# A change to a kernel

A Trainium2 kernel in raw Bass. Each change is traced through the code before it is run; then its result is given, and at the end why.

## The inputs

From the reference program:

~~~python
D_MODEL = 1024
BATCH = 1
SEQ = 256
DEPTH = 1
GRID_W = 64
CTX_LEN = 256
M_HEADS = 8
M_QK_DIM = 64
M_V_DIM = 128
M_QK = M_HEADS * M_QK_DIM
M_V = M_HEADS * M_V_DIM
M_CHUNK = 64
H_HEADS = 8
H_K_DIM = 128
H_V_DIM = 128
H_K = H_HEADS * H_K_DIM
H_V = H_HEADS * H_V_DIM
H_CHUNK = 16
FFN_HIDDEN = 2816
N_MOD = 9
EPS = 1e-6
PROJ_SIZES = (M_QK, M_QK, M_V, M_V, 2 * M_HEADS, 2 * M_HEADS,
              H_K, 2 * H_K, H_V, H_V, D_MODEL, D_MODEL)
DEPTH_2 = 2
D_FF = 2816
NSA_HEADS = 8
NSA_GROUPS = 2
NSA_HPG = NSA_HEADS // NSA_GROUPS
NSA_DH = 64
CMP_BLOCK = 32
CMP_STRIDE = 16
CMP_HIDDEN = 256
SEL_BLOCK = 64
SEL_TOPN = 16
WINDOW = 512
Q_BLOCK = 64
GLA_HEADS = 4
GLA_DK = 128
GLA_DV = 256
GLA_RANK = 16
GLA_TAU = 16.0
GLA_CHUNK = 64
REL_BUCKETS = 32
REL_MAX_DIST = 1024
NEG = -1e30
D_IN = sum(W_IN_SPLITS)
_drawn_inputs = setup_inputs
def setup_inputs(seed=0):
    out = dict(first_inputs(seed))
    for name, value in second_inputs(seed + 1).items():
        if name != "x":
            out[name + "_2"] = value
    return out
def setup_inputs(seed=0):
    import zlib
    import numpy as np
    out = dict(_drawn_inputs(seed))
    spreads = {}
    factors = {'mlstm_norm': 4.247,
     'hgrn_lb_logits': 5.844,
     'hgrn_norm': 2.743,
     'cmp_pos_k_2': 4.309,
     'gla_a_b_2': 2.905,
     'ffn2_norm': 3.015}
    for name, (base, spread) in spreads.items():
        noise = np.random.default_rng([zlib.crc32(name.encode()), seed]).standard_normal(out[name].shape)
        drawn = base * np.exp(spread * noise) if base else spread * noise
        out[name] = jnp.asarray(drawn.astype(out[name].dtype))
    for name, factor in factors.items():
        out[name] = (out[name] * factor).astype(out[name].dtype)
    return out
~~~

## The kernel

This version passes the check below. Parts that the changes do not touch are left out, as marked.

~~~python
import math
import numpy as np
import concourse.bass as bass
from concourse import mybir
from contextlib import ExitStack
F32 = mybir.dt.float32
F32R = mybir.dt.float32r
I32 = mybir.dt.int32
ALU = mybir.AluOpType
ACT = mybir.ActivationFunctionType
AX = mybir.AxisListType
P = 128
D = 1024
KD = D // P
S = 256
ST = S // P
F = 2816
FT = F // P
N = 512
CW = 4
# ... lines 21 to 27 stand in the diff
        def sb(name, shape, dt=F32):
            return ctx.enter_context(nc.sbuf_tensor(name, shape, dt))
        def sem(name):
            return ctx.enter_context(nc.semaphore(name))
        ring = sb("ring", [P, SLOTS, CW, N])
        xT = sb("xT", [P, KD, 2 * S])
        ARENA = 26 * 1024
# ... lines 35 to 37 left out
        def parts(name, at, *shape):
            return nc.alloc_sbuf_tensor_at(name, [P, *shape], F32R, offset=at)
        ring_r = parts("ring_parts", FIRST, SLOTS, CW, N)
        xT_r = parts("xT_parts", AT_XT, KD, 2 * S)
        X = sb("X", [P, 2 * ST, D])
        xn = sb("xn", [P, 2, D])
        ident = sb("ident", [P, P])
# ... lines 45 to 51 stand in the diff
        ss = sb("ss", [P, 2, 4])
        var = sb("var", [P, 4])
        sd = sb("sd", [P, 4])
        spare = sb("spare", [P, 1])
# ... lines 56 to 62 stand in the diff
            v = arena[0:parts, at:at + size]
            if len(shape) == 2:
                return v.rearrange("p (a b) -> p a b", b=shape[1])
            if len(shape) == 3:
# ... lines 67 to 73 stand in the diff
        xTl_r = parts("xT_low_parts", AT_ARENA + 4 * 13312, KD, 2 * S)
        high = parts("ring_high", AT_ARENA + 4 * 17408, SLOTS, CW * N)
        AT_XN = AT_ARENA + 4 * ARENA + 4 * 2 * ST * D
# ... lines 77 to 84 left out
        def x_low(nt, k, t_, parts=False):
# ... lines 86 to 88 left out
        H = 8
        wg = room(ARENA - KD * P, KD, P)
# ... lines 91 to 107 left out
        lf = room(15376, 4, 2 * S)
# ... lines 109 to 120 left out
        bF = sb("bF", [P, 33])
# ... lines 122 to 125 left out
        lbl = sb("lbl", [P, 2, 2, H])
# ... lines 127 to 131 left out
        gains2 = sb("gains2", [P, 6, KD])
# ... lines 133 to 162 left out
        pair = [ctx.enter_context(nc.psum_tensor(f"pair{i}", [P, 2, N], F32)) for i in range(4)]
        bank = [pair[i // 2][:, i % 2, :] for i in range(8)]
        acc, trb, misc = bank[0:4], bank[4:6], bank[6:8]
        loaded = [sem(f"chunk_loaded{i}") for i in range(SLOTS)]
        read = [sem(f"chunk_read{i}") for i in range(SLOTS)]
# ... lines 168 to 183 left out
        consts = sem("consts_loaded")
        more_consts = sem("more_consts_loaded")
        acc_full = sem("acc_full")
        evac = [sem(f"evacuated{i}") for i in range(4)]
# ... lines 188 to 193 stand in the diff
        resid = sem("residual_updated")
        squares = sem("squares_of_half_summed")
        var_done = sem("first_half_squares_kept")
# ... lines 197 to 255 left out
        NCH = t["stream"].shape[0]
        block = ctx.enter_context(nc.Block())
        class Count:
            def __init__(self):
                self.block = 0
# ... lines 261 to 271 stand in the diff
            order = []
            for f in range(FT):
                order.append(("up", f))
# ... lines 275 to 279 left out
        def up(v, i, per):
            return v if i is None else v + i * per
        @block.sync
# ... lines 283 to 290 stand in the diff
            for n in range(turns * SLOTS, NCH):
                sp.wait_ge(read[n % SLOTS], n // SLOTS)
                sp.dma_start(ring[:, n % SLOTS], t["stream"][n]).then_inc(loaded[n % SLOTS], 16)
        @block.tensor
        def _(pe):
            c = Count()
            owed = []
            def mm(o, l, r, start, stop, inc=None):
                m = pe.matmul(o, l, r, start=start, stop=stop)
                if inc is not None:
                    m.then_inc(inc, 1)
                elif owed:
                    m.then_inc(owed.pop(), 1)
            def chunk_wait(n, i=None, per=0):
                pe.wait_ge(loaded[n % SLOTS], up(16 * (n // SLOTS + 1), i, 16 * per))
            def bank_wait(n, i=None, per=0):
                if n >= 4:
                    pe.wait_ge(evac[n % 4], up(n // 4, i, per))
# ... lines 309 to 314 left out
            def group_tile(n, ch, first, last, lhs, width, rows=P, i=None, cper=0, nper=0):
                bank_wait(n, i, nper)
                for k in range(KD):
                    if first and k % CW == 0:
                        chunk_wait(ch + k // CW, i, cper)
                    inc = None
                    if k == KD - 1:
                        inc = acc_full
                    elif last and k == CW - 1:
                        inc = read[ch % SLOTS]
                    mm(acc[n % 4][0:rows, 0:width], lhs(k), ring[:, (ch + k // CW) % SLOTS, k % CW, 0:width],
# ... lines 326 to 373 stand in the diff
                        if h == 0:
                            pe.wait_ge(rstd_done, c.rstd + t_ + 1)
                        for j in range(4):
# ... lines 377 to 379 left out
                            if owed and j == 0:
                                m.then_inc(owed.pop(), 1)
# ... lines 382 to 388 left out
            def ffn(nt):
                block_chunk.append(c.chunk)
                T = nt * P
                settled()
                def weights(j, i, width):
                    slot = (c.chunk + j) % SLOTS
                    at = slice(i * width, (i + 1) * width)
                    return ring_r[:, slot].rearrange("p a b -> p (a b)")[:, at], high[:, slot, at]
                def up_tile(j, f):
# ... lines 398 to 400 left out
                    for q in range(4):
                        part, half = divmod(q, 2) if f == 0 else divmod(q, 2)[::-1]
                        if f == 0 and half == 0:
                            pe.wait_ge(x_split, c.split - (0 if part else nt))
                        o = pair[f % 2][:, half, :]
                        for k in range(4 * part, 4 * part + 4):
                            wl, wh = weights(j, 2 * k + half, P)
                            last = half == 1 and k == KD - 1
                            inc = (up4_full if nt == 4 else up_full) if last else None
# ... lines 410 to 421 left out
                def down_tile(j, i):
# ... lines 423 to 428 left out
                    for f, t_, n in passes:
                        gh, gl = (gh4[:, f % 2, :], gl4[:, f % 2, :]) if nt == 4 else (gh2[:, f % 4, :], gl2[:, f % 4, :])
                        if nt == 4 and f == 0 and n == 1 and t_ == 0:
                            pe.wait_ge(prod4_done, c.f + FT)
                        wl, wh = weights(j, 2 * (f % 2) + n, N)
                        ts_ = slice(t_ * P, (t_ + 1) * P)
                        inc = None
                        if f == FT - 1:
                            inc = dn_full
                        elif n == 1 and t_ == nt - 1:
                            inc = g4_read if nt == 4 else g_read
                        mm3(down_bank(nt, t_, n), gh[:, ts_], gl[:, ts_], wl, wh, f == 0, f == FT - 1, inc)
# ... lines 441 to 446 stand in the diff
                c.block += 1
            def down(nt, kt, src):
                for n in range(2):
                    for k in range(kt):
                        q = n * kt + k
                        ch = c.chunk + q // CW
                        if q % CW == 0:
                            chunk_wait(ch)
                        for t_ in range(nt):
                            if k == 0:
                                bank_wait(c.acc + t_)
                            inc = None
                            if k == kt - 1:
                                inc = acc_full
                            elif q % CW == CW - 1 and t_ == nt - 1:
                                inc = read[ch % SLOTS]
                            mm(acc[(c.acc + t_) % 4][:, :], src[:, k, t_ * P:(t_ + 1) * P],
                               ring[:, ch % SLOTS, q % CW, :], k == 0, k == kt - 1, inc)
                            if k == kt - 1 and q % CW == CW - 1 and t_ == nt - 1:
                                owed.append(read[ch % SLOTS])
# ... lines 467 to 473 stand in the diff
                    for n, t_ in enumerate(tiles):
                        group_tile(c.acc, c.chunk, n == 0, n == len(tiles) - 1,
                                   lambda k: src[:, k, t_ * P:(t_ + 1) * P], width)
# ... lines 477 to 484 left out
            def dense_features(lo, hi, jobs=(0, 1, 2, 3), rows=P):
                for m, j in enumerate(jobs):
                    bank_wait(c.acc)
                    last = m == len(jobs) - 1
                    for k in range(KD):
                        if m == 0 and k % CW == 0:
                            chunk_wait(c.chunk + k // CW)
                        inc = acc_full if k == KD - 1 else read[c.chunk % SLOTS] if last and k == CW - 1 else None
# ... lines 493 to 495 left out
                    c.acc += 1
                owed.append(read[(c.chunk + 1) % SLOTS])
                c.chunk += 2
# ... lines 499 to 505 stand in the diff
                        m.then_inc(tr_full, 1)
                        c.tr += 1
                pe.wait_ge(tr_out, c.tr)
# ... lines 509 to 682 left out
                def turn(h):
                    pe.wait_ge(ns_w, c.ns + h + 1)
                    if c.ns + h:
                        pe.wait_ge(ns_pa, c.ns + h)
                        pe.wait_ge(ns_pb, c.ns + h)
                    L = Lb[:, h % 2, :]
                    for kind in range(2):
                        for u in range(3):
                            o = kind * 384 + u * P
                            pe.transpose(trb[kind][:, u * P:(u + 1) * P], L[:, o:o + P], ident[:, :])
                    for tt in range(2):
                        m = pe.transpose(trb[tt][0:15, 384:N], L[:, 768 + 16 * tt:783 + 16 * tt], ident[:, :])
                    m.then_inc(ns_t, 1)
# ... lines 696 to 720 left out
            def layer():
# ... lines 722 to 753 left out
                pe.wait_ge(attn_done, c.at)
# ... lines 755 to 789 left out
        def _(act):
            c = Count()
            def step(ins):
                c.seq += 1
                ins.then_inc(act_seq, 1)
# ... lines 795 to 824 stand in the diff
                        act.wait_ge(resid, c.resid - 2 * nt + q + 1)
                    elif source == "products":
                        m = c.acc - 4 + q
                        act.wait_ge(evac[m % 4], m // 4 + 1)
# ... lines 829 to 833 left out
                    if n:
                        c.sd += 1
                        act.wait_ge(var_done, c.sd)
                        act.wait_ge(squares, c.squares)
                        act.activation(sd[:, t_:t_ + 1], ss[:, 1, t_:t_ + 1], ACT.Sqrt,
# ... lines 839 to 844 stand in the diff
                    act.wait_ge(x_turned, c.turned)
                    a, b = a_of(t_), b_of(t_)
# ... lines 847 to 852 left out
            def split(b, j):
                ch = block_chunk[b] + j
                act.wait_ge(loaded[ch % SLOTS], 16 * (ch // SLOTS + 1))
                act.activation(high[:, ch % SLOTS, :],
                               ring[:, ch % SLOTS].rearrange("p a b -> p (a b)"), ACT.Copy).then_inc(high_ready, 1)
            def ffn(nt, then_ffn=False):
                def hidden_high(f):
# ... lines 860 to 862 left out
                    act.activation(gh4[:, f % 2, :], gT[:, f, :], ACT.Copy).then_inc(gh4_done, 1)
                def gate_wide(f):
# ... lines 865 to 867 left out
                    act.activation(sil4[:, f % 2, :], pair[f % 2][:, 0, :], ACT.Silu).then_inc(sil4_done, 1)
                def cross_copy(f):
                    act.wait_ge(up_full, c.f + f + 1)
                    if f >= 2:
                        act.wait_ge(both_done, c.f + f - 1)
                    act.activation(cross[:, f % 2, :, :], pair[f % 2][:, :, S:2 * S], ACT.Copy).then_inc(cross_done, 1)
                def gate(f):
                    act.wait_ge(both_done, c.f + f + 1)
                    if f >= 2:
                        act.wait_ge(g_done, c.f + f - 1)
                    act.activation(sil2[:, f % 2, :], both[:, f % 2, 0, :], ACT.Silu).then_inc(sil_done, 1)
                def ahead(j):
                    if j + 3 < BLOCK:
                        split(c.block, j + 3)
                    elif then_ffn and j + 3 < BLOCK + 2:
                        split(c.block + 1, j + 3 - BLOCK)
                split(c.block, 2)
                for j, (what, i) in enumerate(ffn_order(nt)):
# ... lines 886 to 891 stand in the diff
                            sqrt_table()
                    elif nt == 4:
                        if 2 * i + 2 < FT:
                            hidden_high(2 * i + 2)
# ... lines 896 to 909 stand in the diff
                if nt == 2:
                    c.f += FT
                c.block += 1
                c.resid += 2 * nt
            def mlstm():
# ... lines 915 to 918 left out
                for j in range(4):
                    act.wait_ge(acc_full, c.acc + 1)
                    act.activation(km[:, j, :], acc[c.acc % 4][:, :], ACT.Identity,
                                   bias=bF[:, 4 + j:5 + j]).then_inc(evac[c.acc % 4], 1)
# ... lines 923 to 928 left out
                act.activation(lfr[:, 0:S], lfr[:, 0:S], ACT.Exp, scale=-1.0).then_inc(em_done, 1)
# ... lines 930 to 948 left out
            def lower_bounds():
                act.wait_ge(lb_step, 1)
                act.activation(lbl[:, :, :, :], lbl[:, :, :, :], ACT.Exp).then_inc(lb_step, 1)
# ... lines 952 to 1064 left out
            def layer(l):
# ... lines 1066 to 1076 left out
                for x in range(2):
                    act.wait_ge(acc_full, c.acc + 1)
                    act.activation(hid[:, x, :, 0:30],
                                   acc[c.acc % 4][:, 0:64].rearrange("p (a b) -> p a b", b=32)[:, :, 0:30],
                                   ACT.Silu).then_inc(evac[c.acc % 4], 1)
# ... lines 1082 to 1084 left out
                for g in range(2):
                    for t_ in range(2):
                        act.wait_ge(acc_full, c.acc + 1)
                        act.activation(gm2[:, t_, g * N:(g + 1) * N], acc[c.acc % 4][:, :],
                                       ACT.Sigmoid).then_inc(evac[c.acc % 4], 1)
# ... lines 1090 to 1093 left out
                for j in range(4):
                    act.wait_ge(acc_full, c.acc + 1)
                    act.activation(kh[:, j, 0:S], acc[c.acc % 4][:, 0:S], ACT.Copy).then_inc(evac[c.acc % 4], 1)
# ... lines 1097 to 1101 left out
                def take(dst, n, func=ACT.Copy):
                    act.wait_ge(acc_full, c.acc + 1)
                    g, t_ = divmod(n, 2)
                    act.activation(dst[:, t_, g * N:(g + 1) * N], acc[c.acc % 4][:, :],
                                   func).then_inc(evac[c.acc % 4], 1)
# ... lines 1107 to 1118 left out
                split(c.block, 0)
                split(c.block, 1)
                norm(2, "products", lambda t_: gains2[:, 3 * l + 2, :], lambda t_: None, 2)
# ... lines 1122 to 1132 stand in the diff
            hgrn()
            norm(2, "residual", lambda t_: normA[:, 4, :], lambda t_: modT[:, 32:40, 0], 2)
            ffn(2, True)
# ... lines 1136 to 1141 left out
        def _(dve):
            c = Count()
            def step(ins):
# ... lines 1145 to 1186 stand in the diff
                    dve.tensor_scalar(var[:, t_:t_ + 1], ss[:, 0, t_:t_ + 1], EPS, None,
                                      ALU.add).then_inc(var_done, 1)
                c.squares += 2 * nt
                for t_ in range(nt):
                    c.sd += 1
# ... lines 1192 to 1201 stand in the diff
                    dve.wait_ge(x_whole, c.turned + q + 1)
                    high_, whole = xT_r[:, ks, t_ * P:(t_ + 1) * P], x_low(split, ks, t_)
                    step(dve.tensor_copy(high_, whole))
                    dve.tensor_tensor(out=x_low(split, ks, t_, True), in0=whole, in1=high_,
                                      op=ALU.subtract).then_inc(x_split, 1)
                c.turned += 2 * nt
            def low(b, j):
                slot = (block_chunk[b] + j) % SLOTS
                dve.wait_ge(high_ready, b * BLOCK + j + 1)
                w = ring[:, slot].rearrange("p a b -> p (a b)")
                dve.tensor_tensor(out=ring_r[:, slot].rearrange("p a b -> p (a b)"), in0=w, in1=high[:, slot, :],
                                  op=ALU.subtract).then_inc(low_ready, 1)
            def ffn(nt, update, then_ffn=False):
# ... lines 1215 to 1218 left out
                def ahead(j):
                    if j + 3 < BLOCK:
                        low(c.block, j + 3)
                    elif then_ffn and j + 3 < BLOCK + 2:
                        low(c.block + 1, j + 3 - BLOCK)
# ... lines 1224 to 1231 left out
                def both_sum(f):
                    dve.wait_ge(cross_done, c.f + f + 1)
                    dve.tensor_tensor(out=both[:, f % 2, :, :], in0=pair[f % 2][:, :, 0:S], in1=cross[:, f % 2, :, :],
                                      op=ALU.add).then_inc(both_done, 1)
                def product(f):
                    dve.wait_ge(sil_done, c.f + f + 1)
                    fstep(dve.tensor_tensor(out=gf[:, f % 2, :], in0=sil2[:, f % 2, :], in1=both[:, f % 2, 1, :],
                                            op=ALU.mult))
                    if f >= 4:
                        dve.wait_ge(g_read, c.dn + f - 3)
                    fstep(dve.tensor_copy(gh2[:, f % 4, :], gf[:, f % 2, :]))
                    dve.tensor_tensor(out=gl2[:, f % 4, :], in0=gf[:, f % 2, :], in1=gh2[:, f % 4, :],
                                      op=ALU.subtract).then_inc(g_done, 1)
                low(c.block, 2)
                for j, (what, i) in enumerate(ffn_order(nt)):
# ... lines 1247 to 1252 stand in the diff
                    elif nt == 4:
                        if 2 * i + 2 < FT:
                            hidden_low(2 * i + 2)
# ... lines 1256 to 1265 stand in the diff
                        ahead(j)
                    else:
                        ahead(j)
# ... lines 1269 to 1277 left out
            def gated(slot_of):
                def update(t_, n, src, out_of):
# ... lines 1280 to 1285 left out
                    else:
                        ins.then_inc(evac[out_of % 4], 1)
                        dve.wait_ge(evac[out_of % 4], out_of // 4 + 1)
# ... lines 1289 to 1291 left out
            def evacuate(dst, fn):
                dve.wait_ge(acc_full, c.acc + 1)
                fn(dst, acc[c.acc % 4]).then_inc(evac[c.acc % 4], 1)
                c.acc += 1
            def mlstm():
# ... lines 1297 to 1308 left out
                dve.wait_ge(acc_full, c.acc + 1)
                b = acc[c.acc % 4]
                dve.tensor_scalar(igr, b[0:40, :], bF[0:40, 32:33], None, ALU.add)
                dve.tensor_scalar(zr, b[64:104, :], bF[64:104, 32:33], None,
                                  ALU.add).then_inc(evac[c.acc % 4], 1)
# ... lines 1314 to 1426 left out
            def lower_bounds():
                m = den[:, :, :].rearrange("p a b -> p (a b)")
                dve.tensor_scalar(nbF[:, :], bF[:, :], -1.0, None, ALU.mult)
                step(dve.tensor_tensor(out=lb[:, :, :], in0=lbl[:, :, 0, :], in1=lbl[:, :, 1, :], op=ALU.max))
                dve.tensor_tensor(out=lbl[:, :, :, :].rearrange("p a b c -> p b a c")[:, 0], in0=lbl[:, :, 0, :],
                                  in1=lb[:, :, :], op=ALU.subtract)
                dve.tensor_tensor(out=lbl[:, :, 1, :], in0=lbl[:, :, 1, :], in1=lb[:, :, :],
                                  op=ALU.subtract).then_inc(lb_step, 1)
                dve.wait_ge(lb_step, 2)
                step(dve.tensor_tensor(out=omlb[:, :, :], in0=lbl[:, :, 0, :], in1=lbl[:, :, 1, :], op=ALU.add))
                step(dve.reciprocal(omlb[:, :, :], omlb[:, :, :]))
                step(dve.tensor_tensor(out=lb[:, :, :], in0=lbl[:, :, 0, :], in1=omlb[:, :, :], op=ALU.mult))
                dve.tensor_scalar(omlb[:, :, :], lb[:, :, :], -1.0, 1.0, ALU.mult, ALU.add).then_inc(lb_step, 1)
# ... lines 1440 to 1461 left out
                def collect(l):
                    pair = (trb, misc)[l % 2]
                    c.a += 1
                    dve.wait_ge(lv_a, c.a)
                    if c.p:
                        dve.wait_ge(lv_p, c.p)
                    c.p += 1
                    if LEVELS[l] == P:
                        o = Pl[:, :, 0, P:S] if d == 0 else Pl[:, :, 1, 0:P]
                        dve.tensor_copy(o, pair[0][:, :].rearrange("p (h b) -> p h b", b=P)).then_inc(lv_p, 1)
                    else:
                        for st in range(2):
                            ins = dve.copy_predicated(Pl[:, :, st, st * P:(st + 1) * P],
                                                mask[:, l - 1, :].unsqueeze(1).to_broadcast([P, 4, P]),
                                                pair[st][:, :].rearrange("p (h b) -> p h b", b=P))
                        ins.then_inc(lv_p, 1)
# ... lines 1478 to 1630 left out
            def layer(l):
# ... lines 1632 to 1682 left out
                dve.wait_ge(evac[n % 4], n // 4 + 1)
# ... lines 1684 to 1695 left out
                dve.wait_ge(evac[n % 4], n // 4 + 1)
# ... lines 1697 to 1708 left out
                for g in range(2):
                    for t_ in range(2):
                        part = scratch[:, (2 * g + t_) * N:(2 * g + t_ + 1) * N]
                        cols = slice(g * N, (g + 1) * N)
                        gate = gm2[:, t_, D + g * N:D + (g + 1) * N]
                        evacuate(part, lambda o, b: dve.tensor_tensor(out=o, in0=b[:, :], in1=gate, op=ALU.mult))
                        n = c.acc - 1
                        dve.wait_ge(evac[n % 4], n // 4 + 1)
# ... lines 1717 to 1722 left out
            def block_norm(dst, gain, done):
                for t_ in rstds(2):
                    pass
                for n in range(2):
                    for t_ in range(2):
                        cols = slice(n * N, (n + 1) * N)
# ... lines 1729 to 1739 stand in the diff
            dve.wait_ge(ones_set, 1)
            mlstm()
# ... lines 1742 to 1754 left out
        def _(gp):
# ... lines 1756 to 1766 left out
            gp.dma_start(gateB[:, 1, :], t["fgain"][0:1].to_broadcast([P, D])).then_inc(final_in, 16)
# ... lines 1768 to 1772 left out
            gp.dma_start(TB, bass.AP(t["scratch"].tensor, P - 1, [[H * RW - 1, P], [RW, H], [1, S]])).then_inc(
# ... lines 1774 to 1776 left out
            for n in range(2):
                for t_ in range(2):
                    cols = slice(n * N, (n + 1) * N)
# ... lines 1780 to 1787 stand in the diff
def level_masks():
    p = np.arange(P)
# ... lines 1790 to 1807 left out
def kernel(**inputs):
# ... lines 1809 to 1812 left out
    tiles = []
    def add(w, col_lists):
        for g in groups_of(w, col_lists):
            tiles.extend(g[:, k] for k in range(g.shape[1]))
    halves = [r(0, N), r(N, 2 * N)]
    def add_ffn(w_in, w_out, nt):
        up = [np.concatenate([w_in[:, f * P:(f + 1) * P], w_in[:, F + f * P:F + (f + 1) * P]], 1)
# ... lines 1820 to 1823 left out
        if nt == 2:
            order = []
            for f in range(FT):
                order.append((up, f))
                if f % 2 == 0 and 2 <= f <= FT - 4:
                    order.append((down, f // 2 - 1))
# ... lines 1830 to 1836 stand in the diff
        [0, 512, 512, D, D, 16, 16, D, 2 * D, D, D, D])
    add(w, [Q0 + r(N), K0 + r(N), V0 + r(N), V0 + N + r(N), O0 + r(N), O0 + N + r(N), GM0 + r(N), GM0 + N + r(N)])
# ... lines 1839 to 1867 left out
    wg = np.zeros((D, P), np.float32)
    bg = np.zeros(P, np.float32)
    for n, at in enumerate((I0, I0 + 8, F0, F0 + 8)):
        wg[:, 32 * n:32 * n + 8] = w[:, at:at + 8]
        bg[32 * n:32 * n + 8] = b[at:at + 8]
    bF = np.concatenate([b[Q0:V0], b[HQ0:HI0], bg]).reshape(33, P).T
    bT = np.concatenate([b[V0:I0], b[GM0:GH0], b[GH0:], b[HI0:GM0]])[None]
    stream = np.stack(tiles).reshape(-1, CW, P, N).transpose(0, 2, 1, 3)
    def feat(a):
        return np.moveaxis(a.reshape(*a.shape[:-1], KD, P), -1, 0)
    arrays = {
# ... lines 1879 to 1886 stand in the diff
        "mgain": v["mlstm_norm"],
        "hgain": v["hgrn_norm"],
# ... lines 1889 to 1912 left out
~~~

## The check

Each version is built for the chip and then run in the instruction-level simulator with its race detector on. The run must end, and the outputs must be finite and agree with the reference within bounds. A version can fail by a data race, a semaphore race, a deadlock, NaN or inf, wrong values, a read of memory that it has not written, or a refusal by the build. The simulator fills memory that was never written with NaN and refuses most reads of bytes that still belong to an earlier tile. The race detector takes semaphore waits and drains, with what follows from them, as order. Queue order serves between TensorE's matmuls and transposes, except in the row-tile case below; on another engine it does not order a compute instruction's write after an earlier compute instruction's read, whatever the distance. It also counts as data races, when nothing orders them, two engines on one PSUM bank and 32-partition quadrant, reads included; two matmuls from different row tiles of one tiling mode into one bank and quadrant; and two Pool instructions in which different Q7 cores both read or both write the same 16 partitions, the cores being counted from each operand's start partition. A wait on an engine's compute instruction covers its earlier compute instructions. Most reads of SBUF or PSUM bytes last written under another tensor's name are refused, padding included.

## Change 1, to the kernel above

~~~diff
--- before.py
+++ after.py
@@ -21,7 +21,8 @@
 FIRST = 16512
 SLOTS = 4
 EPS = 1e-6
-MODS = (0, 1, 3, 4, 6, 7, 2, 5, 8)
+MODS = ((0, 1), (3, 4), (6, 7), (2, 5), (8,))
+MOD_TILES = 14
 def build(nc, t, out):
     ctx = ExitStack()
     with ctx:
@@ -45,7 +46,7 @@
         cT = sb("cT", [P, KD, 2])
         scT = sb("scT", [P, KD, 2])
         gains = sb("gains", [P, 3, KD])
-        pick = sb("pick", [2, 2, P])
+        pick = sb("pick", [P, 2, P])
         modT = sb("modT", [P, 48, 2])
         normA = sb("normA", [P, 5, KD])
         gateB = sb("gateB", [P, 4, D])
@@ -56,7 +57,7 @@
         rstd = sb("rstd", [P, 4])
         diag = sb("diag", [P, 4, P])
         tmp = sb("tmp", [P, 2, N])
-        modrow = sb("modrow", [2, 2, N])
+        modrow = sb("modrow", [P, 2, N])
         def room(at, *shape, parts=P):
             size = int(np.prod(shape))
             assert at + size <= ARENA
@@ -67,7 +68,8 @@
                 return v.rearrange("p (a b c) -> p a b c", b=shape[1], c=shape[2])
             return v
         gT = room(0, FT, 2 * S)
-        adab = room(0, 18 * N, parts=2)
+        mod_w = [xn[:, :, :].rearrange("p a (b c) -> p (a b) c", c=N), room(18 * N, CW, N)]
+        adab = [gateB[:, 1 + q // 2, (q % 2) * N:(q % 2 + 1) * N] for q in range(4)] + [tmp[:, 0, :]]
         junk = room(FT * 2 * S, 4, N)
         sil4 = room(FT * 2 * S + D, 2, N)
         xTl = room(13312, KD, 2 * S)
@@ -188,6 +190,13 @@
         tr_full = sem("transposed")
         tr_out = sem("transposed_out")
         sc_done = sem("sc_done")
+        mod_loaded = [sem(f"modulation_chunk_loaded{i}") for i in range(2)]
+        mod_read = [sem(f"modulation_chunk_read{i}") for i in range(2)]
+        mod_full = sem("modulation_products")
+        mod_row = sem("modulation_rows")
+        mod_turned = sem("modulation_turned")
+        mod_kept = sem("modulation_kept")
+        late_consts = sem("late_consts_loaded")
         bc_full = sem("gate_rows_broadcast")
         bc_out = sem("gate_rows_out")
         mod_done = sem("mod_done")
@@ -261,11 +270,12 @@
                 self.f = self.fstep = self.dn = self.full = self.turn = 0
                 self.chunk = self.acc = self.tr = self.bc = self.resid = self.squares = self.sd = self.rstd = self.turned = self.split = self.seq = 0
                 self.hn = self.y = self.d = self.e = self.g = self.a = self.p = 0
-                self.lf = self.ns = self.layer = self.at = 0
+                self.lf = self.ns = self.layer = self.at = self.mod = 0
         block_chunk = []
         def down_bank(nt, t_, n):
             return bank[4 + t_ if n == 0 else t_] if nt == 4 else bank[4 + 2 * t_ + n]
         BLOCK = FT + FT // 2
+        QUAD = KD
         def ffn_order(nt):
             if nt == 4:
                 return [("up", f) for f in range(FT)] + [("down", i) for i in range(FT // 2)]
@@ -283,8 +293,17 @@
         def _(sp):
             for j in range(SLOTS):
                 sp.dma_start(ring[:, j], t["stream"][j]).then_inc(loaded[j], 16)
-            turns = NCH // SLOTS
-            with sp.Fori(1, turns) as i:
+            turns, whole = NCH // SLOTS, (QUAD + MOD_TILES + 2) // SLOTS + 1
+            for n in range(SLOTS, SLOTS * whole):
+                sp.wait_ge(read[n % SLOTS], n // SLOTS)
+                sp.dma_start(ring[:, n % SLOTS], t["stream"][n]).then_inc(loaded[n % SLOTS], 16)
+                f = n - QUAD - 3
+                if 0 <= f < MOD_TILES:
+                    for s in range(2):
+                        if f:
+                            sp.wait_ge(mod_read[s], f)
+                        sp.dma_start(mod_w[s], t["mods"][2 * f + s]).then_inc(mod_loaded[s], 16)
+            with sp.Fori(whole, turns) as i:
                 for j in range(SLOTS):
                     sp.wait_ge(read[j], i)
                     sp.dma_start(ring[:, j], t["stream"][i * SLOTS + j]).then_inc(loaded[j], 16)
@@ -326,48 +345,58 @@
                        k == 0, k == KD - 1, inc)
                 if last:
                     owed.append(read[(ch + 1) % SLOTS])
+            def quad_part(q, k, w, inc=None):
+                groups = 2 * len(MODS[q])
+                for g in range(groups):
+                    mm(bank[4 + q % 2][32 * g:32 * g + 2, :], scT[:, k, :], w[:, g, :], k == 0, k == KD - 1,
+                       inc if g == groups - 1 else None)
+            def quad_turn(q):
+                pe.wait_ge(mod_row, q + 1)
+                if q:
+                    pe.wait_ge(mod_kept, q)
+                for g in range(4):
+                    rows_ = slice(32 * g, 32 * g + 2)
+                    for j in range(4):
+                        at = 2 * (4 * g + j)
+                        mm(bank[6][:, at:at + 2], modrow[rows_, q % 2, j * P:(j + 1) * P], ident[rows_, rows_],
+                           True, True, mod_turned if (g, j) == (3, 3) else None)
+            def gate_row(n):
+                q, g, r = GATE_ROWS[n][:3]
+                pe.wait_ge(mod_row, q + 1)
+                if n == 0:
+                    pe.wait_ge(mod_kept, 3)
+                    pe.wait_ge(late_consts, LATE_CONSTS)
+                if n >= 2:
+                    pe.wait_ge(bc_out, n - 1)
+                rows_ = slice(32 * g, 32 * g + 2)
+                mm(bank[6 + n % 2][:, :], pick[rows_, r, :], modrow[rows_, q % 2, :], True, True, bc_full)
             def modulation():
                 pe.wait_ge(consts, FIRST_CONSTS)
                 pe.wait_ge(sc_done, 1)
-                def rows_of(g, i=None):
-                    group_tile(c.acc + g, c.chunk + 2 * g, True, True, lambda k: scT[:, k, :], N, 2, i, 2, 1)
-                def turn(g, i=None):
-                    pe.wait_ge(evac[g % 4], up(g // 4 + 1, i, 1))
-                    if g >= 2:
-                        pe.wait_ge(tr_out, up(g - 1, i, 4))
-                    for j in range(4):
-                        m = pe.matmul(trb[g % 2][:, 2 * j:2 * j + 2], modrow[:, g % 2, j * P:(j + 1) * P],
-                                      ident[0:2, 0:2], start=True, stop=True)
-                        if j == 0 and owed:
-                            m.then_inc(owed.pop(), 1)
-                    m.then_inc(tr_full, 1)
-                rows_of(0)
-                for g in range(1, 4):
-                    rows_of(g)
-                    turn(g - 1)
-                with pe.Fori(0, 2) as i:
-                    for g in range(4, 8):
-                        rows_of(g, i)
-                        turn(g - 1, i)
-                turn(11)
-                c.acc += 12
-                c.chunk += 24
-                c.tr += 12
-                def spread(g):
-                    n = c.acc + g
-                    pe.wait_ge(evac[n % 4], n // 4 + 1)
-                    for r in range(2 if g < 2 else 1):
-                        if c.bc >= 2:
-                            pe.wait_ge(bc_out, c.bc - 1)
-                        mm(misc[c.bc % 2][:, :], pick[:, r, :], modrow[:, g % 2, :], True, True, bc_full)
-                        c.bc += 1
-                rows_of(0)
-                for g in range(1, 6):
-                    rows_of(g)
-                    spread(g - 1)
-                spread(5)
-                c.acc += 6
-                c.chunk += 12
+                for k in range(KD):
+                    chunk_wait(c.chunk)
+                    quad_part(0, k, ring[:, c.chunk % SLOTS], mod_full if k == KD - 1 else None)
+                    owed.append(read[c.chunk % SLOTS])
+                    c.chunk += 1
+                quad_turn(0)
+            def beside_up(f):
+                for s in range(2 if f < MOD_TILES else 0):
+                    n = 2 * f + s
+                    q, k = 1 + n // KD, n % KD
+                    if k == 0 and q >= 2:
+                        pe.wait_ge(mod_row, q - 1)
+                    pe.wait_ge(mod_loaded[s], 16 * (f + 1))
+                    if q < 4:
+                        quad_part(q, k, mod_w[s], mod_full if k == KD - 1 else None)
+                    else:
+                        quad_part(q, 2 * k, mod_w[s])
+                        quad_part(q, 2 * k + 1, mod_w[s][:, 2:4, :], mod_full if 2 * k + 1 == KD - 1 else None)
+                    owed.append(mod_read[s])
+                if f in (5, 9):
+                    quad_turn((f - 1) // 4)
+                if f in (13, 15, 17, 19):
+                    gate_row(f - 13)
+                    gate_row(f - 12)
             def norm(nt, for_ffn=False):
                 for h in range(2):
                     for t_ in range(nt):
@@ -441,6 +470,8 @@
                     owed.append(read[(c.chunk + j) % SLOTS])
                 for j, (what, i) in enumerate(ffn_order(nt)):
                     (up_tile if what == "up" else down_tile)(j, i)
+                    if nt == 4 and what == "up":
+                        beside_up(i)
                 c.chunk += BLOCK
                 if nt == 2:
                     c.f += FT
@@ -467,7 +498,7 @@
                     c.acc += nt
                 c.chunk += 2 * kt // CW
             def settled():
-                for n in range(c.acc - 4, c.acc):
+                for n in range(max(c.acc - 4, 0), c.acc):
                     pe.wait_ge(evac[n % 4], n // 4 + 1)
             def dense_tokens(groups, tiles, src, width=N):
                 for g in range(groups):
@@ -499,7 +530,8 @@
             def flips(src, tiles, kt):
                 for t_ in tiles:
                     for u in range(kt // 4):
-                        pe.wait_ge(tr_out, c.tr - 1)
+                        if c.tr >= 2:
+                            pe.wait_ge(tr_out, c.tr - 1)
                         for j in range(4):
                             m = pe.transpose(trb[c.tr % 2][:, j * P:(j + 1) * P],
                                              src[:, t_, (4 * u + j) * P:(4 * u + j + 1) * P], ident[:, :])
@@ -795,30 +827,35 @@
                 act.wait_ge(act_seq, c.seq)
             act.dma_start(cT[:, :, :], t["cT"]).then_inc(consts, 16)
             act.dma_start(ident[:, :], t["ident"]).then_inc(consts, 16)
-            act.dma_start(pick[:, :, :], t["pick"]).then_inc(consts, 16)
-            act.dma_start(adab, t["adab"]).then_inc(consts, 16)
+            for g in range(4):
+                rows_ = slice(32 * g, 32 * g + 2)
+                act.dma_start(gateB[rows_, 1:3, :], t["adab"][2 * g:2 * g + 2, 0:4 * N]).then_inc(consts, 16)
             act.dma_start(gains[:, :, :], t["gains"]).then_inc(more_consts, 16)
-            act.dma_start(bF[:, :], t["bF"]).then_inc(more_consts, 16)
-            act.dma_start(wg, t["wg"]).then_inc(more_consts, 16)
-            act.dma_start(lbl[:, :, :, :], t["lbl"]).then_inc(more_consts, 16)
-            act.dma_start(gains2[:, :, :], t["gains2"]).then_inc(more_consts, 16)
             act.dma_start(X[:, 0:2, :], t["x"]).then_inc(more_consts, 16)
             act.dma_start(X[:, 2:4, :], t["ctx"]).then_inc(more_consts, 16)
+            for g in range(2):
+                act.dma_start(tmp[32 * g:32 * g + 2, 0, :], t["adab"][2 * g:2 * g + 2, 4 * N:5 * N]).then_inc(
+                    late_consts, 16)
+            act.dma_start(pick[:, :, :], t["pick"]).then_inc(late_consts, 16)
+            act.dma_start(bF[:, :], t["bF"]).then_inc(late_consts, 16)
+            act.dma_start(wg, t["wg"]).then_inc(late_consts, 16)
+            act.dma_start(lbl[:, :, :, :], t["lbl"]).then_inc(late_consts, 16)
+            act.dma_start(gains2[:, :, :], t["gains2"]).then_inc(late_consts, 16)
             def modulation():
                 act.wait_ge(consts, FIRST_CONSTS)
                 act.activation(scT[:, :, :], cT[:, :, :], ACT.Silu).then_inc(sc_done, 1)
-                c.acc += 12
-                for g in range(6):
-                    for r in range(2 if g < 2 else 1):
-                        act.wait_ge(bc_full, c.bc + 1)
-                        slot = 3 if r else g // 2
-                        act.activation(gateB[:, slot, (g % 2) * N:(g % 2 + 1) * N], misc[c.bc % 2][:, :], ACT.Copy,
-                                       scale=1.0 if slot == 1 else 0.5).then_inc(bc_out, 1)
-                        c.bc += 1
-                c.acc += 6
+                sqrt_table()
+            def beside_up(f):
+                if f == 1:
+                    lower_bounds()
+                for n in (f - 14, f - 13) if f in (14, 16, 18, 20) else ():
+                    act.wait_ge(bc_full, n + 1)
+                    slot, half, scale = GATE_ROWS[n][3:]
+                    act.activation(gateB[:, slot, half * N:(half + 1) * N], bank[6 + n % 2][:, :], ACT.Copy,
+                                   scale=scale).then_inc(bc_out, 1)
             def sqrt_table():
                 act.activation(spare[:, :], ident[:, 0:1], ACT.Sqrt)
-            def norm(nt, source, a_of=None, b_of=None, split=0):
+            def norm(nt, source, a_of=None, b_of=None, split=0, ahead=None):
                 for q in range(2 * nt):
                     n, t_ = divmod(q, nt)
                     if source == "residual":
@@ -839,6 +876,8 @@
                                        bias=var[:, t_:t_ + 1]).then_inc(sd_done, 1)
                 if a_of is None:
                     return
+                if ahead:
+                    ahead()
                 for q in range(2 * nt):
                     h, t_ = divmod(q, nt)
                     c.turned += 1
@@ -886,6 +925,7 @@
                     if nt == 4 and what == "up":
                         gate_wide(i)
                         ahead(j)
+                        beside_up(i)
                         if i >= FT - 2:
                             hidden_high(i - FT + 2)
                         if i == FT - 1:
@@ -896,14 +936,11 @@
                         ahead(j)
                         if 2 * i + 3 < FT:
                             hidden_high(2 * i + 3)
-                    elif what == "up" and i < FT - 1:
-                        cross_copy(i)
-                        ahead(j)
-                        gate(i)
                     elif what == "up":
                         cross_copy(i)
                         gate(i)
-                        sqrt_table()
+                        if i == FT - 1:
+                            sqrt_table()
                         ahead(j)
                     else:
                         ahead(j)
@@ -1122,11 +1159,9 @@
                 ffn(2, l == 0)
             modulation()
             act.wait_ge(more_consts, MORE_CONSTS)
-            lower_bounds()
-            sqrt_table()
-            split(0, 0)
+            norm(4, "inputs", lambda t_: normA[:, t_ // 2, :], lambda t_: modT[:, 0:8, t_ // 2], 4,
+                 lambda: split(0, 0))
             split(0, 1)
-            norm(4, "inputs", lambda t_: normA[:, t_ // 2, :], lambda t_: modT[:, 0:8, t_ // 2], 4)
             ffn(4)
             norm(4, "residual", lambda t_: normA[:, 2 + t_ // 2, :], lambda t_: modT[:, 16:24, t_ // 2])
             mlstm()
@@ -1145,42 +1180,39 @@
                 c.seq += 1
                 ins.then_inc(dve_seq, 1)
                 dve.wait_ge(dve_seq, c.seq)
+            def quad_row(q):
+                dve.wait_ge(mod_full, q + 1)
+                if q == 4:
+                    dve.wait_ge(late_consts, LATE_CONSTS)
+                rows_ = 32 * 2 * len(MODS[q])
+                dve.tensor_tensor(out=modrow[0:rows_, q % 2, :], in0=bank[4 + q % 2][0:rows_, :],
+                                  in1=adab[q][0:rows_, :], op=ALU.add).then_inc(mod_row, 1)
+            def quad_keep(q):
+                dve.wait_ge(mod_turned, q + 1)
+                dve.tensor_copy(modT[:, 16 * q:16 * q + 16, :],
+                                bank[6][:, 0:32].rearrange("p (a b) -> p a b", b=2)).then_inc(mod_kept, 1)
+                dve.wait_ge(mod_kept, q + 1)
+                for r in range(2 if q < 2 else 1):
+                    c.mod += 1
+                    dve.scalar_tensor_tensor(out=normA[:, 2 * q + r, :], in0=modT[:, 16 * q + 8:16 * q + 16, r],
+                                             scalar=1.0, in1=gains[:, q, :], op0=ALU.add,
+                                             op1=ALU.mult).then_inc(mod_done, 1)
+                dve.wait_ge(mod_done, c.mod)
             def modulation():
                 dve.wait_ge(consts, FIRST_CONSTS)
-                def row(g, i=None):
-                    n = c.acc + g
-                    dve.wait_ge(acc_full, up(n + 1, i, 4))
-                    a = adab[:, n * N:(n + 1) * N] if i is None else adab[:, bass.ds(i * (4 * N) + n * N, N)]
-                    dve.tensor_tensor(out=modrow[:, n % 2, :], in0=acc[n % 4][0:2, :], in1=a,
-                                      op=ALU.add).then_inc(evac[n % 4], 1)
-                def collect(g, i=None):
-                    dve.wait_ge(tr_full, up(g + 1, i, 4))
-                    at = slice(4 * g, 4 * g + 4) if i is None else bass.ds(i * 16 + 4 * g, 4)
-                    dve.tensor_copy(modT[:, at, :],
-                                    trb[g % 2][:, 0:8].rearrange("p (a b) -> p a b", b=2)).then_inc(tr_out, 1)
-                row(0)
-                for g in range(1, 4):
-                    row(g)
-                    collect(g - 1)
-                with dve.Fori(0, 2) as i:
-                    for g in range(4, 8):
-                        row(g, i)
-                        collect(g - 1, i)
-                collect(11)
-                c.acc += 12
-                c.tr += 12
-                for g in range(6):
-                    if g >= 2:
-                        dve.wait_ge(bc_full, 2 * (g - 1) if g <= 3 else g + 1)
-                    row(g)
-                c.acc += 6
-                dve.wait_ge(tr_out, c.tr)
+                quad_row(0)
                 dve.wait_ge(more_consts, MORE_CONSTS)
-                for u, (s, r) in enumerate(((0, 0), (0, 1), (1, 0), (1, 1), (2, 0))):
-                    dve.scalar_tensor_tensor(out=normA[:, u, :], in0=modT[:, (2 * s + 1) * 8:(2 * s + 2) * 8, r],
-                                             scalar=1.0, in1=gains[:, s, :], op0=ALU.add,
-                                             op1=ALU.mult).then_inc(mod_done, 1)
-                dve.wait_ge(mod_done, 5)
+                quad_keep(0)
+            def beside_up(f):
+                if f == 1:
+                    dve.wait_ge(late_consts, LATE_CONSTS)
+                    lower_bounds()
+                if f in (4, 8, 12):
+                    quad_row(f // 4)
+                if f in (6, 10):
+                    quad_keep((f - 2) // 4)
+                if f == 14:
+                    quad_row(4)
             def rstds(nt):
                 for t_ in range(nt):
                     dve.wait_ge(squares, c.squares + t_ + 1)
@@ -1192,10 +1224,12 @@
                     dve.wait_ge(sd_done, c.sd)
                     step(dve.reciprocal(rstd[:, t_:t_ + 1], sd[:, t_:t_ + 1]))
                     yield t_
-            def norm(nt, split=0):
+            def norm(nt, split=0, ahead=None):
                 for t_ in rstds(nt):
                     dve.tensor_scalar(diag[:, t_, :], ident[:, :], rstd[:, t_:t_ + 1], None,
                                       ALU.mult).then_inc(rstd_done, 1)
+                if ahead:
+                    ahead()
                 for q in range(2 * nt if split else 0):
                     h, t_ = divmod(q, nt)
                     ks = slice(4 * h, 4 * h + 4)
@@ -1247,6 +1281,7 @@
                     if nt == 4 and what == "up":
                         product_wide(i)
                         ahead(j)
+                        beside_up(i)
                         if i >= FT - 1:
                             hidden_low(0)
                             hidden_low(1)
@@ -1256,10 +1291,6 @@
                         ahead(j)
                         if 2 * i + 3 < FT:
                             hidden_low(2 * i + 3)
-                    elif what == "up" and i < FT - 1:
-                        both_sum(i)
-                        ahead(j)
-                        product(i)
                     elif what == "up":
                         both_sum(i)
                         product(i)
@@ -1729,11 +1760,8 @@
                         dve.scalar_tensor_tensor(out=dst[:, t_, cols], in0=X[:, t_, cols], scalar=rstd[:, t_:t_ + 1],
                                                  in1=gain[:, cols], op0=ALU.mult, op1=ALU.mult).then_inc(done, 1)
             modulation()
-            dve.wait_ge(bc_out, 8)
-            lower_bounds()
-            low(0, 0)
+            norm(4, 4, lambda: low(0, 0))
             low(0, 1)
-            norm(4, 4)
             ffn(4, gated(lambda t_: 0 if t_ < 2 else 3))
             norm(4)
             dve.memset(ones[:, :], 1.0).then_inc(ones_set, 1)
@@ -1780,8 +1808,11 @@
                     gp.wait_ge(out_done, 2 * n + t_ + 1)
                     gp.dma_start(out[0, t_ * P:(t_ + 1) * P, cols], xn[:, t_, cols]).then_inc(stored, 16)
             gp.wait_ge(stored, 64)
-FIRST_CONSTS = 16 * 4
-MORE_CONSTS = 16 * 7
+FIRST_CONSTS = 16 * 6
+MORE_CONSTS = 16 * 3
+LATE_CONSTS = 16 * 7
+GATE_ROWS = [(3, h, 0, 0, h, 0.5) for h in range(2)] + [(3, h, 1, 3, h, 0.5) for h in range(2)] + \
+            [(3, 2 + h, 0, 1, h, 1.0) for h in range(2)] + [(4, h, 0, 2, h, 0.5) for h in range(2)]
 LAYER = 16 * 5
 MASK_FLOOR = -1e25
 SEGMENTS = ((0, 128), (128, 384), (384, 512), (512, 768), (768, 775), (784, 799))
@@ -1830,7 +1861,16 @@
             order += [(down, FT // 2 - 2), (down, FT // 2 - 1)]
         for of, i in order:
             tiles.extend(of[i][:, k] for k in range(CW))
-    add(v["ada_w"][0], [m * D + h for m in MODS for h in halves])
+    ada = [np.concatenate([v["ada_w"][0][:, m * D:(m + 1) * D] for m in mods], 1).reshape(KD, P, -1, N)
+           .transpose(0, 2, 1, 3) for mods in MODS]
+    tiles.extend(ada[0].reshape(-1, P, N))
+    mods = np.concatenate([a.reshape(-1, CW, P, N) for a in ada[1:]]).transpose(0, 2, 1, 3)
+    biases = [np.concatenate([v["ada_b"][0][m * D:(m + 1) * D] for m in ms] + [np.zeros(2 * D, np.float32)])[:2 * D]
+              .reshape(4, N) for ms in MODS]
+    pick = np.zeros((P, 2, P), np.float32)
+    for g in range(4):
+        for i in range(2):
+            pick[32 * g + i, i] = 1
     add_ffn(v["ffn1_w_in"][0], v["ffn1_w_out"][0], 4)
     w, b = v["mix_w_in"][0], v["mix_b_in"][0]
     Q0, K0, V0, O0, I0, F0, HQ0, HF0, HI0, HG0, GM0, GH0 = np.cumsum(
@@ -1879,8 +1919,9 @@
         "stream": stream,
         "cT": feat(np.stack([v["c"][0], v["c_ctx"]])).transpose(0, 2, 1),
         "ident": np.eye(P, dtype=np.float32),
-        "pick": np.repeat(np.eye(2, dtype=np.float32)[:, :, None], P, 2),
-        "adab": np.repeat(np.concatenate([v["ada_b"][0][m * D:(m + 1) * D] for m in MODS])[None], 2, 0),
+        "mods": mods,
+        "pick": pick,
+        "adab": np.repeat(np.concatenate(biases, 1), 2, 0),
         "gains": feat(np.stack([v["ffn1_norm"][0], v["mix_norm"][0], v["ffn2_norm"][0]])),
         "bF": bF,
         "bT": bT,
~~~

### Trace

1. The hunks in the diff's order:
- `MODS` becomes five groups of at most two, and `MOD_TILES` is 14.
- `pick` and `modrow` grow from 2 partitions to 128.
- `adab` becomes views of `gateB` slots 1 and 2 and of `tmp[:, 0]`. `mod_w` aliases `xn` and arena 18*N.
- New semaphores `mod_*` and `late_consts`; `QUAD` = 8.
- The sync queue gets an unrolled head with the `mods` loads.
- TensorE: `quad_part` (banks 4 and 5), `quad_turn` (bank 6), `gate_row` (banks 6 and 7), `beside_up`.
- `settled` and `flips` are guarded for small counts.
- ScalarE: constants split three ways, gate rows beside the up tiles, new norm order.
- VectorE: `quad_row`, `quad_keep`, new norm order, merged FFN branches.
- Constant totals, `GATE_ROWS`, and the host arrays `mods`, `adab` and `pick`.

2. Host shapes. A pair of modulations gives 2048 columns, so `reshape(KD, P, -1, N).transpose(0, 2, 1, 3)` gives [8, 4, 128, 512]. Quad 0 becomes 32 tiles, which is 8 stream chunks and matches `QUAD`. Quads 1 to 3 give 24 chunks; quad 4, [8, 2, 128, 512], reshapes to 4. The total of 28 equals 2 * 14. In the last four, groups 0 and 1 hold k even and groups 2 and 3 hold k odd, as `w[:, g, :]` and `[:, 2:4, :]` read them. `adab` is [8, 2560], with rows 2g and 2g+1 equal.

3. Semaphore totals. `consts` receives cT, ident and four bias loads: 6 * 16. `more_consts` receives gains, x and ctx: 3 * 16. `late_consts` receives two `tmp` loads, pick, bF, wg, lbl and gains2: 7 * 16. All three agree with the constants.

4. Sync queue. `whole` = (8+14+2)//4 + 1 = 7, so n runs from 4 to 27. The index f = n - 11 covers 0..13 at n = 11..24. Load f waits for `mod_read[s]` at f, and PE waits for `mod_loaded[s]` at 16(f+1). At f = 0 it needs stream chunk 11, whose slot needs `read[3]` at 2, for chunk 7. That increment is owed after quad 0's k = 7 and is popped by the first `quad_turn(0)` matmul. No cycle appears here.

5. Do the loads overwrite live data? `mod_w[1]` is arena 9216..11264, which is `gT` tiles 18..21. The last use is at f = 13, so the write of tile 18 comes five up tiles later. `product_wide`'s own wait is left out. Whether the first norm uses `xn` is also left out and settles nothing here.

6. `quad_part(0, k)`: with `scT[:, k, :]` stationary, M = 2 and the output is `bank[4][32*g:32*g+2, :]` for g = 0..3. The written partitions are 0-1, 32-33, 64-65 and 96-97. Each g has its own quadrant, so the four `start` flags at k = 0 clear different zero regions. The Trainium skill's PSUM page says that inactive partitions of a written quadrant have their bits set with the data untouched. Partitions 2..31 of each quadrant therefore receive no data from these matmuls.

7. Who writes the bias bytes? `act.dma_start(gateB[rows_, 1:3, :], t["adab"][2 * g:2 * g + 2, 0:4 * N])` has `rows_ = slice(32 * g, 32 * g + 2)`. Eight partitions of `gateB` slots 1 and 2 are loaded. The destination is [2, 2, 1024] against a source of [2, 2048]; the element counts agree at 4096, and whether the builder wants equal rank is not printed. In `tmp[:, 0]` only partitions 0-1 and 32-33 are loaded.

8. `quad_row(0)` reads after `mod_full` reaches 1. Here `rows_ = 32 * 2 * len(MODS[q])` = 32 * 2 * 2 = 128. The instruction is `tensor_tensor(out=modrow[0:128, 0, :], in0=bank[4][0:128, :], in1=adab[0][0:128, :])`. Are the other 120 partitions written before this? For `in1` they are `gateB[:, 1, 0:512]` on partitions 2..31, 34..63, 66..95 and 98..127. Later writers include `gate_row` results copied by ScalarE at up tile 14 onward, and the `fgain` broadcast into `gateB[:, 1]` for the final norm. Both come long after. No printed memset covers `gateB`, and the earlier version first wrote it from the gate broadcasts.

9. The same question for `in0`: bank 4 is `pair[2]`. Before `quad_part(0)` no printed TensorE instruction uses it, since `modulation()` opens the PE program's work and norm and FFN follow. Partitions 2..31 of each quadrant are therefore unwritten in PSUM too. The removed code had `acc[n % 4][0:2, :]` and a two-row `adab`, so every byte it read had been produced. The widened read takes 120 of 128 partitions from never-written memory in both operands. It happens on every schedule, because this instruction is unconditional.

10. Do those lanes reach an output? `quad_turn` reads `modrow[rows_]` with two rows per group, and `gate_row` the same, so the garbage would stay in unused rows. That limits the damage to numbers, but the check counts the read itself, and the lanes hold NaN.

11. `quad_turn(0)` next. It issues `mm(bank[6][:, at:at + 2], modrow[rows_, ...], ident[rows_, rows_], ...)` for g = 0..3, with K = 2 starting at partitions 0, 32, 64 and 96. The skill's TensorE page says the row tile follows the operands' start partition, so these are four row tiles. Each writes all 128 partitions of bank 6 with no wait between g values; columns 6..7 of g = 0 and 8..9 of g = 1 meet in one bank and quadrant. Queue order does not serve across row tiles of one tiling mode in one bank and quadrant, so this is a second fault, a bank race. It comes after `mod_row` reaches 1, hence after step 8's read.

12. Is `gate_row` of the same kind? Bank 6 takes n = 0, 2, 4, 6 with groups 0, 0, 2, 0, and `bc_out` at n-1 separates consecutive users. `mod_kept` at 3 separates it from `quad_turn(2)`. That suspicion closes.

13. Ranking. The read by `quad_row(0)` is unconditional and precedes `quad_turn(0)`, whose row tiles collide in bank 6. Forecast: the run is refused at the first `quad_row` for reading never-written partitions. The row-tile race is the next likeliest report, if the detector speaks first or the unwritten lanes are tolerated.

Verdict before the run: it reads memory that it has not written, or goes out of bounds (chance of passing: 7 in 100).

### Result

The version read memory that it had not written, or went out of bounds.

~~~text
RuntimeError: Attempt to read data for psum tensor pair2 (id: 3) accessed memory that's partially uninitialized
~~~

## Trying a fix

Steps 8 and 9 found it: `pair2` holds bank 4, where `quad_row(0)` reads 128 partitions and eight were written. Reading two rows per group cures `in0` and `adab` alike, for every quad. Step 11's row-tile collision in bank 6 needs its own waits.

~~~diff
--- before.py
+++ after.py
@@ -357,8 +357,10 @@
                 for g in range(4):
                     rows_ = slice(32 * g, 32 * g + 2)
+                    if g:
+                        pe.wait_ge(mod_turned, 4 * q + g)
                     for j in range(4):
                         at = 2 * (4 * g + j)
                         mm(bank[6][:, at:at + 2], modrow[rows_, q % 2, j * P:(j + 1) * P], ident[rows_, rows_],
-                           True, True, mod_turned if (g, j) == (3, 3) else None)
+                           True, True, mod_turned if j == 3 else None)
             def gate_row(n):
                 q, g, r = GATE_ROWS[n][:3]
@@ -1185,9 +1187,11 @@
                 if q == 4:
                     dve.wait_ge(late_consts, LATE_CONSTS)
-                rows_ = 32 * 2 * len(MODS[q])
-                dve.tensor_tensor(out=modrow[0:rows_, q % 2, :], in0=bank[4 + q % 2][0:rows_, :],
-                                  in1=adab[q][0:rows_, :], op=ALU.add).then_inc(mod_row, 1)
+                for g in range(2 * len(MODS[q])):
+                    rows_ = slice(32 * g, 32 * g + 2)
+                    ins = dve.tensor_tensor(out=modrow[rows_, q % 2, :], in0=bank[4 + q % 2][rows_, :],
+                                            in1=adab[q][rows_, :], op=ALU.add)
+                ins.then_inc(mod_row, 1)
             def quad_keep(q):
-                dve.wait_ge(mod_turned, q + 1)
+                dve.wait_ge(mod_turned, 4 * q + 4)
                 dve.tensor_copy(modT[:, 16 * q:16 * q + 16, :],
                                 bank[6][:, 0:32].rearrange("p (a b) -> p a b", b=2)).then_inc(mod_kept, 1)
~~~

Every row now read was written by `quad_part` and by the bias loads, and the last `tensor_tensor` raises `mod_row` once per quad. In `quad_turn` each row tile waits for the previous one; `mod_turned` rises four times per quad, and VectorE waits for `4 * q + 4`. The new risk is that count. Aliases of `xn` and waits in left-out lines may still hide a fault, yet the printed order looks closed, so a pass is more likely than not. Chance of passing: 77 in 100.

The patched version passed the check.

The patched version passed, so the per-group reads and the group waits do not fail the check together; no run tested either hunk alone, and it was not run on a chip. The patch cures the fault. It gives up the single wide `tensor_tensor` per quad and any overlap between the row tiles of one `quad_turn`. The forecast's "`mod_turned` rises four times per quad" is false for quads 3 and 4: `quad_turn` runs for q = 0, 1 and 2.

## Why change 1 failed

The deciding rule is the check's refusal of bytes that nothing has written, which the message confirms for the PSUM operand. The message names no instruction; `quad_row(0)`, the first reader printed, is likely it. The Trainium skill's PSUM page says that a written quadrant's inactive partitions keep their data. Before the change, `row` read only the rows that its matmul had produced.

On a chip this read alone would be harmless: the failing `quad_turn` and `gate_row` take only the two written rows of each group. The same kernel's row-tile hazard in `quad_turn` is a separate matter.

The trace in hindsight. The forecast was right; steps 6, 8 and 9 decided it. Step 8 is imprecise where it puts the later writers of `gateB[:, 1, 0:512]` "at up tile 14 onward": tile 14 copies n = 0 and 1 into slot 0, and slot 1 is first written by n = 4 at tile 18; the finding stands. The result settles the PSUM operand. The unwritten bias operand was not reported, and the row-tile race of step 11 was not run to a report; the patched version has neither. Step 5 left open a wait in `product_wide`, on a left-out line, and whether the first norm uses `xn`. Step 7 left open the rank of the bias load, and the patched version keeps that load as it was.

To carry over. When small matmul outputs are packed at 32-partition offsets and then read by one wide instruction, count, for every operand, the partitions written so far against those the reader covers. Check also whether small-K matmuls from different row tiles write one bank and quadrant with no wait between them.
